# A change to a kernel

A Trainium2 kernel in Tile. Each change is traced through the code before it is run; then its result is given, and at the end why.

## The inputs

From the reference program:

~~~python
D_MODEL = 1024
BATCH = 1
SEQ = 1024
DEPTH = 1
FOX_HEADS = 8
FOX_HEAD_DIM = 64
FOX_WIDTH = FOX_HEADS * FOX_HEAD_DIM
RET_HEADS = 4
RET_HEAD_DIM = 128
RET_WIDTH = RET_HEADS * RET_HEAD_DIM
MIX_WIDTH = FOX_WIDTH + RET_WIDTH
D_FF = 4 * D_MODEL
Q_BLOCK = 128
RET_CHUNK = 128
ROPE_BASE = 10000.0
EPS = 1e-6
N_MOD = 6
IN_COLS = 4 * FOX_WIDTH + FOX_HEADS + 4 * RET_WIDTH
kernel_name = "hybrid_fox_retention_adaln_block"
_drawn_inputs = setup_inputs
def setup_inputs(seed: int = 0) -> dict:
    key = jax.random.key(seed)
    ks = jax.random.split(key, 16)
    nrm = jax.random.normal
    f32 = jnp.float32
    return {
        "x": nrm(ks[0], (BATCH, SEQ, D_MODEL), f32),
        "c": nrm(ks[1], (BATCH, D_MODEL), f32),
        "w_ada": nrm(ks[2], (DEPTH, D_MODEL, N_MOD * D_MODEL), f32) * (0.5 * D_MODEL ** -0.5),
        "b_ada": nrm(ks[3], (DEPTH, N_MOD * D_MODEL), f32) * 0.02,
        "w_in": nrm(ks[4], (DEPTH, D_MODEL, IN_COLS), f32) * D_MODEL ** -0.5,
        "b_forget": 2.0 + 0.5 * nrm(ks[5], (DEPTH, FOX_HEADS), f32),
        "q_norm_gain": 1.0 + 0.05 * nrm(ks[6], (DEPTH, FOX_HEAD_DIM), f32),
        "k_norm_gain": 1.0 + 0.05 * nrm(ks[7], (DEPTH, FOX_HEAD_DIM), f32),
        "fox_out_gain": 1.0 + 0.05 * nrm(ks[8], (DEPTH, FOX_HEADS, FOX_HEAD_DIM), f32),
        "ret_out_gain": 1.0 + 0.05 * nrm(ks[9], (DEPTH, RET_HEADS, RET_HEAD_DIM), f32),
        "w_out": nrm(ks[10], (DEPTH, MIX_WIDTH, D_MODEL), f32) * MIX_WIDTH ** -0.5,
        "w_mlp_in": nrm(ks[11], (DEPTH, D_MODEL, D_FF), f32) * D_MODEL ** -0.5,
        "w_mlp_out": nrm(ks[12], (DEPTH, D_FF, D_MODEL), f32) * D_FF ** -0.5,
    }
def setup_inputs(seed=0):
    import zlib
    import numpy as np
    out = dict(_drawn_inputs(seed))
    spreads = {}
    factors = {'b_forget': 2.821,
     'q_norm_gain': 8.0,
     'k_norm_gain': 8.0,
     'fox_out_gain': 8.0,
     'ret_out_gain': 8.0}
    for name, (base, spread) in spreads.items():
        noise = np.random.default_rng([zlib.crc32(name.encode()), seed]).standard_normal(out[name].shape)
        drawn = base * np.exp(spread * noise) if base else spread * noise
        out[name] = __import__('jax').numpy.asarray(drawn.astype(out[name].dtype))
    for name, factor in factors.items():
        out[name] = (out[name] * factor).astype(out[name].dtype)
    return out
~~~

## The kernel

This version passes the check below.

~~~python
import math
from contextlib import ExitStack
import numpy as np
import concourse.bass as bass
import concourse.tile as tile
from concourse import mybir
from concourse.masks import make_identity, make_upper_triangular
from concourse._compat import with_exitstack
F32 = mybir.dt.float32
F32R = mybir.dt.float32r
AF = mybir.ActivationFunctionType
ALU = mybir.AluOpType
AX = mybir.AxisListType
PSUM = bass.MemoryType.PSUM
DRAM = bass.MemoryType.DRAM
P = 128
S = 1024
D = 1024
NT = S // P
NK = D // P
FH, FD = 8, 64
RH, RD = 4, 128
FW = FH * FD
RW = RH * RD
DFF = 4 * D
EPS = 1e-6
OFF_FL = 4 * FW
OFF_R = OFF_FL + FH
CH = 512
NEG = -3.0e38
GAMMA = [1.0 - 2.0 ** (-5.0 - h) for h in range(RH)]
def _log1p_coefs(deg=10):
    k = np.arange(200)
    node = 0.5 + 0.5 * np.cos(np.pi * (k + 0.5) / 200)
    p = np.polynomial.chebyshev.Chebyshev.fit(node, np.log1p(node) / node, deg, domain=[0, 1])
    return [float(v) for v in p.convert(kind=np.polynomial.Polynomial).coef]
@with_exitstack
def tile_block(
    ctx: ExitStack,
    tc: tile.TileContext,
    x: bass.AP,
    c: bass.AP,
    w_ada: bass.AP,
    b_ada: bass.AP,
    w_in: bass.AP,
    b_forget: bass.AP,
    q_gain: bass.AP,
    k_gain: bass.AP,
    fox_gain: bass.AP,
    ret_gain: bass.AP,
    w_out: bass.AP,
    w_up: bass.AP,
    w_down: bass.AP,
    rope: bass.AP,
    rconst: bass.AP,
    out: bass.AP,
):
    nc = tc.nc
    V, A, G, T, Q = nc.vector, nc.scalar, nc.gpsimd, nc.tensor, nc.sync
    cp = ctx.enter_context(tc.tile_pool(name="cp", bufs=1))
    wp = ctx.enter_context(tc.tile_pool(name="wp", bufs=1))
    dp = ctx.enter_context(tc.tile_pool(name="dp", bufs=1, space=DRAM))
    def tagged(tag, bufs):
        def make(shape, name, dt=F32):
            return wp.tile(shape, dt, tag=tag, name=name, bufs=bufs)
        return make
    s8 = tagged("s8", 18)
    mr = tagged("mr", 2)
    f4 = tagged("f4", 5)
    raw = tagged("raw", 2)
    ra = tagged("ra", 1)
    t2 = tagged("t2", 3)
    r2 = tagged("r2", 4)
    def f32(ap):
        return ap.bitcast(F32)
    ident = cp.tile([P, P], F32, name="ident")
    make_identity(nc, ident)
    tri = cp.tile([P, P], F32, name="tri")
    G.memset(tri, 1.0)
    G.affine_select(out=tri, in_=tri, compare_op=ALU.is_ge, fill=0.0, base=0, pattern=[[1, P]], channel_multiplier=-1)
    sm = cp.tile([P, 210], F32, name="sm")
    used = [0]
    def cols(n):
        used[0] += n
        return sm[:, used[0] - n : used[0]]
    ones, mhalf, e_base, qkg, kgc, bfc = (cols(1) for _ in range(6))
    r_x, c_sb, c_act = cols(8), cols(8), cols(8)
    rc = cols(12)
    bT = cols(48)
    mcol = cols(48)
    st_a, st_b = [cols(8) for _ in range(2)], [cols(4) for _ in range(2)]
    V.memset(ones, 1.0)
    V.memset(mhalf, -0.5)
    V.memset(e_base, math.e)
    def mod(m, k):
        return mcol[:, 8 * m + k : 8 * m + k + 1]
    rows_d = dp.tile([4, D], F32, name="rows_d")
    z_d = dp.tile([FH, S], F32, name="z_d")
    lf_d = dp.tile([FH, S], F32, name="lf_d")
    nc_d = dp.tile([FH, S], F32, name="nc_d")
    gf_d = dp.tile([S, FW], F32, name="gf_d")
    mixr_d = dp.tile([NT // 2, P, 4 * CH], F32, name="mixr_d")
    def rsqrt_(ap, n):
        G.tensor_tensor(ap, ap, mhalf.to_broadcast([P, n]), op=ALU.pow)
    def split_w(raw_ap, h_ap, l_ap, eng=V):
        A.copy(h_ap, raw_ap)
        eng.tensor_tensor(l_ap, raw_ap, f32(h_ap), op=ALU.subtract)
    px = ctx.enter_context(tc.tile_pool(name="px", bufs=1, space=PSUM))
    p1 = ExitStack()
    pr_ = p1.enter_context(tc.tile_pool(name="pr", bufs=3, space=PSUM))
    pb = p1.enter_context(tc.tile_pool(name="pb", bufs=4, space=PSUM))
    def xbank(name):
        return px.tile([P, CH], F32, tag="x", name=name)
    def bank(name):
        return pb.tile([P, CH], F32, tag="b", name=name)
    def rbank(name):
        return pr_.tile([P, CH], F32, tag="r", name=name)
    wada_v = w_ada.rearrange("(p j) e -> p j e", j=8)
    x_v = x.rearrange("(g i p) d -> g p i d", i=2, p=P)
    win_v = w_in.rearrange("(k p) e -> p k e", p=P)
    Q.dma_start(c_sb, c.rearrange("(p j) -> p j", j=8))
    ada_m = {}
    def load_ada_m(k):
        ada_m[k] = s8([P, 8, 2, P], f"wam{k}")
        for m in range(2):
            Q.dma_start(ada_m[k][:, :, m, :], wada_v[:, :, m * D + k * P : m * D + (k + 1) * P])
    early = []
    bsb = t2([48, P], "bsb")
    Q.dma_start(bsb, b_ada.rearrange("(a p) -> a p", p=P))
    load_ada_m(0)
    xg = []
    for g in range(4):
        xg.append(s8([P, 2, D], f"x{g}"))
        for i in range(2):
            Q.dma_start(xg[g][:, i, :], x_v[g][:, i, :])
        if g == 1:
            wr = raw([P, 2, CH], "wr_first")
            Q.dma_start(wr, win_v[:, 0:2, OFF_R + 3 * RW : OFF_R + 4 * RW])
            early.append(wr)
            load_ada_m(1)
        if g == 2:
            load_ada_m(2)
    A.activation(c_act, c_sb, AF.Sigmoid)
    V.tensor_tensor(c_act, c_act, c_sb, op=ALU.mult)
    bps = xbank("bps")
    T.transpose(bps[:, :48], bsb, ident[:48, :48])
    V.tensor_copy(bT, bps[:, :48])
    for m in (1, 4):
        V.tensor_scalar(bT[:, 8 * m : 8 * m + 8], bT[:, 8 * m : 8 * m + 8], 1.0, None, op0=ALU.add)
    def ada_sum(w, n=8):
        for j in range(2):
            V.tensor_scalar(w[:, j], w[:, j], c_act[:, j : j + 1], None, op0=ALU.mult)
        for j in range(2, n):
            a = w[:, j % 2]
            V.scalar_tensor_tensor(a, w[:, j], c_act[:, j : j + 1], a, op0=ALU.mult, op1=ALU.add)
    def ada_cols(w, ms, k, n=8):
        ps = xbank(f"mps{ms[0]}_{k}")
        rows = [(0, ones), (1, ones)] + [(j, c_act[:, j : j + 1]) for j in range(n, 8)]
        for i, m in enumerate(ms):
            for r, (j, rhs) in enumerate(rows):
                T.matmul(ps[:, i : i + 1], w[:, j, i, :], rhs, start=(r == 0), stop=(r == len(rows) - 1))
        for i, m in enumerate(ms):
            V.tensor_tensor(mod(m, k), ps[:, i : i + 1], bT[:, 8 * m + k : 8 * m + k + 1], op=ALU.add)
    def ada_piece(m, k):
        w = ra([P, 8, 1, P], f"wa{m}_{k}")
        Q.dma_start(w[:, :, 0, :], wada_v[:, :, m * D + k * P : m * D + (k + 1) * P])
        ada_sum(w)
        ada_cols(w, [m], k)
    def norm_x(t):
        xt = xg[t // 2][:, t % 2, :]
        rr = r_x[:, t : t + 1]
        for n in range(2):
            sq = r2([P, CH], f"xsq{t}{n}")
            A.activation(sq, xt[:, n * CH : (n + 1) * CH], AF.Square, accum_out=st_a[n][:, t : t + 1])
        V.tensor_tensor(rr, st_a[0][:, t : t + 1], st_a[1][:, t : t + 1], op=ALU.add)
        V.tensor_scalar(rr, rr, 1.0 / D, EPS, op0=ALU.mult, op1=ALU.add)
        rsqrt_(rr, 1)
        V.tensor_scalar(xt, xt, rr, None, op0=ALU.mult)
    hT = {}
    def make_hT(k, t0, n):
        if k not in hT:
            hT[k] = s8([P, 2, S], f"hT{k}", F32R)
        ht = hT[k]
        tp = rbank(f"tp{k}_{t0}")[:, : n * P]
        for i in range(n):
            t = t0 + i
            T.transpose(tp[:, i * P : (i + 1) * P], xg[t // 2][:, t % 2, k * P : (k + 1) * P], ident)
        h32 = t2([P, CH], f"h32_{k}_{t0}")[:, : n * P]
        A.activation(h32, tp, AF.Identity, bias=mod(0, k), scale=mod(1, k))
        hs = slice(t0 * P, (t0 + n) * P)
        V.tensor_copy(ht[:, 0, hs], h32)
        G.tensor_tensor(ht[:, 1, hs], h32, f32(ht[:, 0, hs]), op=ALU.subtract)
    def load_win(k, col, name):
        wr = raw([P, 2, CH], f"wr_{name}_{k}")
        Q.dma_start(wr, win_v[:, k : k + 2, col : col + CH])
        return wr
    def proj_group(name, col, half, evac, hook=None, toks=None, leng=V):
        toks = toks or range(4 * half, 4 * half + 4)
        ps, wr = {}, None
        for k in range(NK):
            if hook:
                hook(k)
            if k % 2 == 0:
                wr = early.pop(0) if early else load_win(k, col, f"{name}{half}")
            ws = f4([P, 2, CH], f"ws_{name}{half}_{k}", F32R)
            split_w(wr[:, k % 2, :], ws[:, 0, :], ws[:, 1, :], leng)
            for n, t in enumerate(toks):
                if k == 0:
                    ps[t] = (bank if n < 4 else rbank)(f"pp_{name}_{t}")
                hh = hT[k][:, 0, t * P : (t + 1) * P]
                hl = hT[k][:, 1, t * P : (t + 1) * P]
                T.matmul(ps[t], hh, ws[:, 0, :], start=(k == 0), stop=False)
                T.matmul(ps[t], hh, ws[:, 1, :], start=False, stop=False)
                T.matmul(ps[t], hl, ws[:, 0, :], start=False, stop=(k == NK - 1))
        for t in toks:
            evac(t, ps[t])
    def proj_block(name, col, evac, hook=None):
        for half in range(2):
            proj_group(name, col, half, evac, hook)
    def copy_out(t, dst, src):
        if t % 2 == 0:
            A.copy(dst, src)
        else:
            V.tensor_copy(dst, src)
    nat = {}
    def nat_tile(name, t):
        if (name, t // 4) not in nat:
            nat[name, t // 4] = s8([P, 4, CH], f"{name}{t // 4}")
        return nat[name, t // 4][:, t % 4, :]
    fox = {}
    def fox_tile(name, n):
        if (name, n) not in fox:
            fox[name, n] = s8([P, 2, NT, P], f"{name}{n}")
        return fox[name, n]
    def fox_pair_of(name, pr):
        return fox[name, pr // 2][:, pr % 2]
    def evac_fox(name):
        def go(t, ps):
            if name != "fv":
                sq = t2([P, CH], f"sq_{name}{t}")
                A.activation(sq, ps, AF.Square)
            for n in range(2):
                d = fox_tile(name, n)[:, :, t, :]
                (A.copy if n == 0 else V.tensor_copy)(d, ps[:, n * 256 : (n + 1) * 256].rearrange("p (a d) -> p a d", d=P))
            if name == "fv":
                return
            st = st_a[t % 2]
            V.tensor_reduce(st, sq.rearrange("p (h d) -> p h d", d=FD), axis=AX.X, op=ALU.add)
            V.tensor_scalar(st, st, 1.0 / FD, EPS, op0=ALU.mult, op1=ALU.add)
            rsqrt_(st, FH)
            for n in range(2):
                d = fox_tile(name, n)[:, :, t, :].rearrange("p a (h d) -> p a h d", d=FD)
                r = st[:, 4 * n : 4 * n + 4].rearrange("p (a h) -> p a h", h=2).unsqueeze(3).to_broadcast([P, 2, 2, FD])
                G.tensor_tensor(d, d, r, op=ALU.mult)
        return go
    tabs = {}
    def evac_rope(name):
        def go(t, ps):
            d = nat_tile(name, t)
            if name == "rk":
                V.tensor_tensor(
                    d.rearrange("p (h d) -> p h d", d=RD),
                    ps.rearrange("p (h d) -> p h d", d=RD),
                    rc[:, 0:4].unsqueeze(2).to_broadcast([P, RH, RD]),
                    op=ALU.mult,
                )
            else:
                copy_out(t, d, ps)
            dv = d.rearrange("p (a d) -> p a d", d=64)
            ac = r2([P, 2 * RH, 64], f"ac_{name}{t}")
            as_ = r2([P, 2 * RH, 64], f"as_{name}{t}")
            cs = tabs["cs"]
            G.tensor_tensor(ac, dv, cs[:, t, 0:64].unsqueeze(1).to_broadcast([P, 2 * RH, 64]), op=ALU.mult)
            G.tensor_tensor(as_, dv, cs[:, t, 64:128].unsqueeze(1).to_broadcast([P, 2 * RH, 64]), op=ALU.mult)
            V.tensor_tensor(dv[:, 0::2, :], ac[:, 0::2, :], as_[:, 1::2, :], op=ALU.subtract)
            V.tensor_tensor(dv[:, 1::2, :], as_[:, 0::2, :], ac[:, 1::2, :], op=ALU.add)
        return go
    def load_gain(g):
        t = f4([P, CH], f"gain_{g.tensor.name}")
        Q.dma_start(t, g.partition_broadcast(P))
        return t
    def evac_rg(t, ps):
        d = nat_tile("gr", t)
        A.activation(d, ps, AF.Sigmoid)
        V.tensor_tensor(d, ps, d, op=ALU.mult)
        G.tensor_tensor(d, d, tabs["ret"], op=ALU.mult)
    def evac_og(t, ps):
        sg = t2([P, CH], f"sgf{t}")
        A.activation(sg, ps, AF.Sigmoid)
        G.tensor_tensor(sg, sg, tabs["fox"], op=ALU.mult)
        Q.dma_start(gf_d[t * P : (t + 1) * P, :], sg)
    def forget_logits():
        wfr = t2([P, NK, 40], "wfr")
        V.memset(wfr, 0.0)
        for o in (0, 32):
            Q.dma_start(wfr[:, :, o : o + FH], win_v[:, :, OFF_FL : OFF_FL + FH])
        wf = t2([P, NK, 40], "wf", F32R)
        V.tensor_copy(wf, wfr)
        V.tensor_tensor(wf[:, :, 32:40], wfr[:, :, 0:8], f32(wf[:, :, 0:8]), op=ALU.subtract)
        zz = s8([P, 2, S], "zz")
        z, zl = zz[:, 0, :], zz[:, 1, :]
        for half in range(2):
            fp = bank(f"fp{half}")
            hs = slice(half * CH, (half + 1) * CH)
            for k in range(NK):
                T.matmul(fp[:40, :], wf[:, k, :], hT[k][:, 0, hs], start=(k == 0), stop=False)
                T.matmul(fp[:40, :], wf[:, k, :], hT[k][:, 1, hs], start=False, stop=(k == NK - 1))
            A.copy(zl[:FH, hs], fp[32:40, :])
            V.scalar_tensor_tensor(z[:FH, hs], fp[:FH, :], bfc[:FH, :], zl[:FH, hs], op0=ALU.add, op1=ALU.add)
        Q.dma_start(z_d, z[:FH, :])
    def log_gates():
        W = S // 16
        zt = t2([P, 4, W], "zt")
        zz, e, p_, u = (zt[:, n, :] for n in range(4))
        Q.dma_start(zz, z_d.rearrange("h (a w) -> (h a) w", w=W))
        V.scalar_tensor_tensor(u, zz, -1.0, zz, op0=ALU.mult, op1=ALU.min)
        V.tensor_scalar(zz, zz, 0.0, None, op0=ALU.min)
        G.tensor_tensor(e, e_base.to_broadcast([P, W]), u, op=ALU.pow)
        co = _log1p_coefs()
        G.tensor_scalar(p_, e, co[-1], co[-2], op0=ALU.mult, op1=ALU.add)
        for a in reversed(co[:-2]):
            G.tensor_tensor(p_, p_, e, op=ALU.mult)
            G.tensor_scalar(p_, p_, a, None, op0=ALU.add)
        G.tensor_tensor(p_, p_, e, op=ALU.mult)
        G.tensor_tensor(p_, zz, p_, op=ALU.subtract)
        Q.dma_start(lf_d.rearrange("h (a w) -> (h a) w", w=W), p_)
    def forget_cumsum():
        cc = s8([P, 2, S], "cc")
        Q.dma_start(cc[:FH, 0, :], lf_d)
        V.tensor_tensor_scan(
            cc[:FH, 1, :], ones[:FH, :].to_broadcast([FH, S]), cc[:FH, 0, :], 0.0, op0=ALU.mult, op1=ALU.subtract
        )
        Q.dma_start(nc_d, cc[:FH, 1, :])
    mix_ret = {}
    def retention():
        st = None
        for ch in range(NT):
            q, k, v, gr = (nat[n, ch // 4][:, ch % 4, :] for n in ("rq", "rk", "rv", "gr"))
            hd = [slice(r * RD, (r + 1) * RD) for r in range(RH)]
            qp = rbank(f"rqp{ch}")
            for r in range(RH):
                T.transpose(qp[:, hd[r]], q[:, hd[r]], ident)
            qT = r2([P, CH], f"rqT{ch}")
            A.copy(qT, qp)
            yield
            kp = rbank(f"rkp{ch}")
            for r in range(RH):
                T.transpose(kp[:, hd[r]], k[:, hd[r]], ident)
            kT = r2([P, CH], f"rkT{ch}")
            A.copy(kT, kp)
            yield
            ip = rbank(f"rip{ch}")
            for r in range(RH):
                T.matmul(ip[:, hd[r]], kT[:, hd[r]], qT[:, hd[r]], start=True, stop=True)
            V.tensor_tensor(
                kT.rearrange("p (h d) -> p h d", d=P),
                ip.rearrange("p (h d) -> p h d", d=P),
                tri.unsqueeze(1).to_broadcast([P, RH, P]),
                op=ALU.mult,
            )
            yield
            op = rbank(f"rop{ch}")
            for r in range(RH):
                T.matmul(op[:, hd[r]], kT[:, hd[r]], v[:, hd[r]], start=True, stop=(ch == 0))
                if ch:
                    T.matmul(op[:, hd[r]], qT[:, hd[r]], st[:, hd[r]], start=False, stop=True)
            yield
            if ch + 1 < NT:
                up = rbank(f"rup{ch}")
                for r in range(RH):
                    T.matmul(up[:, hd[r]], k[:, hd[r]], v[:, hd[r]], start=True, stop=True)
                new = r2([P, CH], f"rst{ch}")
                gb = rc[:, 8:12].unsqueeze(2).to_broadcast([P, RH, P])
                nv, uv = new.rearrange("p (h d) -> p h d", d=P), up.rearrange("p (h d) -> p h d", d=P)
                if st is None:
                    V.tensor_tensor(nv, uv, gb, op=ALU.mult)
                else:
                    V.tensor_tensor(new, up, st, op=ALU.add)
                    G.tensor_tensor(nv, nv, gb, op=ALU.mult)
                st = new
            yield
            o = r2([P, CH], f"ro{ch}")
            A.activation(o, op, AF.Square)
            s = st_b[ch % 2]
            ov = o.rearrange("p (h d) -> p h d", d=P)
            V.tensor_reduce(s, ov, axis=AX.X, op=ALU.add)
            V.scalar_tensor_tensor(s, s, 1.0 / RD, rc[:, 4:8], op0=ALU.mult, op1=ALU.add)
            rsqrt_(s, RH)
            V.tensor_tensor(
                ov, op.rearrange("p (h d) -> p h d", d=P), s.unsqueeze(2).to_broadcast([P, RH, P]), op=ALU.mult
            )
            G.tensor_tensor(o, o, gr, op=ALU.mult)
            yield
            mp = rbank(f"rmp{ch}")
            for r in range(RH):
                T.transpose(mp[:, hd[r]], o[:, hd[r]], ident)
            if ch % 2 == 0:
                mix_ret[ch // 2] = mr([P, 2, 2, CH], f"mixr{ch // 2}", F32R)
            mx = mix_ret[ch // 2][:, ch % 2]
            A.copy(mx[:, 0, :], mp)
            V.tensor_tensor(mx[:, 1, :], mp, f32(mx[:, 0, :]), op=ALU.subtract)
            if ch % 2:
                Q.dma_start(mixr_d[ch // 2], f32(mix_ret[ch // 2].rearrange("p c m e -> p (c m e)")))
            yield
    ret = retention()
    pieces = [(m, k) for m in (2, 3, 4, 5) for k in range(NK)]
    tick = [0]
    def ada_hook(k):
        tick[0] += 1
        if pieces and tick[0] % 5 in (0, 2):
            ada_piece(*pieces.pop(0))
    def ret_hook(n):
        def go(k):
            ada_hook(k)
            for _ in range(n):
                next(ret, None)
        return go
    def first_hook(k):
        if k + 3 < NK:
            load_ada_m(k + 3)
        ada_sum(ada_m[k], 6)
        ada_cols(ada_m[k], [0, 1], k, 6)
        make_hT(k, 0, 4)
        if k == 0:
            norm_x(4)
            norm_x(5)
        make_hT(k, 4, 2)
    for t in range(4):
        norm_x(t)
    tabs["ret"] = load_gain(ret_gain)
    proj_group("rg", OFF_R + 3 * RW, 0, evac_rg, first_hook, range(6), G)
    norm_x(6)
    norm_x(7)
    proj_group("rg", OFF_R + 3 * RW, 1, evac_rg, lambda k: make_hT(k, 6, 2), range(6, 8))
    Q.dma_start(rc, rconst)
    for r in range(2):
        Q.dma_start(qkg[r * FD : (r + 1) * FD, :], q_gain.unsqueeze(1))
        Q.dma_start(kgc[r * FD : (r + 1) * FD, :], k_gain.unsqueeze(1))
    Q.dma_start(bfc[:FH, :], b_forget.unsqueeze(1))
    V.scalar_tensor_tensor(qkg, qkg, 1.0 / math.sqrt(FD), kgc, op0=ALU.mult, op1=ALU.mult)
    tabs["cs"] = f4([P, NT, P], "cs")
    Q.dma_start(tabs["cs"], rope.rearrange("(t p) e -> p t e", p=P))
    forget_logits()
    proj_group("rq", OFF_R, 0, evac_rope("rq"), ada_hook)
    log_gates()
    proj_group("rq", OFF_R, 1, evac_rope("rq"), ada_hook)
    forget_cumsum()
    proj_block("rk", OFF_R + RW, evac_rope("rk"), ada_hook)
    def evac_rv(t, ps):
        copy_out(t, nat_tile("rv", t), ps)
    proj_group("rv", OFF_R + 2 * RW, 0, evac_rv, ada_hook)
    proj_group("rv", OFF_R + 2 * RW, 1, evac_rv, ret_hook(2))
    proj_group("fq", 0, 0, evac_fox("fq"), ret_hook(2))
    proj_group("fq", 0, 1, evac_fox("fq"), ret_hook(1))
    proj_block("fk", FW, evac_fox("fk"), ret_hook(1))
    proj_group("fv", 2 * FW, 0, evac_fox("fv"), ret_hook(1))
    tabs["fox"] = load_gain(fox_gain)
    proj_group("fv", 2 * FW, 1, evac_fox("fv"), ret_hook(1))
    assert not pieces
    lo, hi = slice(0, 64), slice(64, 128)
    ROWS = ((lo, hi), (hi, lo))
    mix_fox = [None] * 4
    nm2 = [r_x, c_sb]
    den2 = [cols(16) for _ in range(2)]
    rr2 = [cols(8) for _ in range(2)]
    def prep_pair(pr):
        k32 = ra([P, S], f"k32_{pr}")
        for half in (1, 0):
            tp = xbank(f"ktp{pr}{half}")
            for i in range(4):
                T.transpose(tp[:, i * P : (i + 1) * P], fox_pair_of("fk", pr)[:, half * 4 + i, :], ident)
            V.tensor_copy(k32[:, half * CH : (half + 1) * CH], tp)
        kt = [s8([P, 2, S], f"kt{pr}{n}", F32R) for n in range(2)]
        for n, (own, oth) in enumerate(ROWS):
            A.copy(kt[n][own, 0, :], k32[own, :])
            V.tensor_copy(kt[n][oth, 0, :], k32[own, :])
            V.tensor_tensor(kt[n][own, 1, :], k32[own, :], f32(kt[n][own, 0, :]), op=ALU.subtract)
        yield kt
        q32 = ra([P, S], f"q32_{pr}")
        for half in (1, 0):
            tp = xbank(f"qtp{pr}{half}")
            for i in range(4):
                T.transpose(tp[:, i * P : (i + 1) * P], fox_pair_of("fq", pr)[:, half * 4 + i, :], ident)
            V.tensor_scalar(q32[:, half * CH : (half + 1) * CH], tp, qkg, None, op0=ALU.mult)
        qt = s8([P, 2, S], f"qt{pr}", F32R)
        wh = s8([P, 2, S], f"wh{pr}")
        for n in range(2):
            Q.dma_start(wh[:, n, :], nc_d[2 * pr + n, :].partition_broadcast(P))
        for n, (own, oth) in enumerate(ROWS):
            A.copy(qt[own, n, :], q32[own, :])
            V.tensor_tensor(qt[oth, n, :], q32[own, :], f32(qt[own, n, :]), op=ALU.subtract)
        yield qt, wh
    for n, m in enumerate((2, 5, 4, 3)):
        gp = rbank(f"gp{m}")
        T.transpose(gp[:8, :P], mcol[:, 8 * m : 8 * m + 8], ident)
        gs = t2([8, P], f"gs{m}")
        V.tensor_copy(gs, gp[:8, :P])
        Q.dma_start(rows_d[n, :].rearrange("(k p) -> k p", p=P), gs)
    def prep_all(pr):
        g = prep_pair(pr)
        kt = next(g)
        return kt, *next(g)
    proj_group("og", 3 * FW, 0, evac_og, ret_hook(1))
    first = prep_pair(0)
    ops = (next(first),)
    proj_group("og", 3 * FW, 1, evac_og, ret_hook(1))
    ops += next(first)
    assert next(ret, None) is None
    p1.close()
    p2 = ExitStack()
    pS = p2.enter_context(tc.tile_pool(name="pS", bufs=2, space=PSUM))
    pT = p2.enter_context(tc.tile_pool(name="pT", bufs=2, space=PSUM))
    pA = p2.enter_context(tc.tile_pool(name="pA", bufs=1, space=PSUM))
    def fox_scores(pr, n, i, ops, den, p):
        kt, qt, wh = ops
        own = ROWS[n][0]
        W = (i + 1) * P
        dg = slice(i * P, W)
        G.affine_select(
            out=wh[:, n, dg], in_=wh[:, n, dg], compare_op=ALU.is_ge, fill=NEG, base=0, pattern=[[-1, P]], channel_multiplier=1
        )
        sp = pS.tile([P, S], F32, tag="S", name=f"S{pr}{n}{i}")
        for c0 in range(0, W, CH):
            c_ = slice(c0, min(c0 + CH, W))
            T.matmul(sp[:, c_], qt[:, n, dg], kt[n][:, 0, c_], start=True, stop=False)
            T.matmul(sp[:, c_], qt[own, n, dg], kt[n][own, 1, c_], start=False, stop=True)
        mc = nm2[n][:, i : i + 1]
        V.tensor_tensor_reduce(p[:, :W], sp[:, :W], wh[:, n, :W], -1.0, 3.4e38, op0=ALU.add, op1=ALU.min, accum_out=mc)
        A.activation(p[:, :W], p[:, :W], AF.Exp, bias=mc, scale=-1.0, accum_out=den[:, 2 * i + n : 2 * i + n + 1])
    def fox_values(pr, n, g, ps, av, j):
        i0 = max(j - 4 * g, 0)
        cs_ = slice(i0 * P, CH)
        tp = pT.tile([P, CH], F32, tag="T", name=f"pt{pr}{n}{g}{j}")
        for i in range(i0, 4):
            T.transpose(tp[:, i * P : (i + 1) * P], ps[i][:, j * P : (j + 1) * P], ident)
        pt = r2([P, CH], f"pT{pr}{n}{g}{j}")
        (V.tensor_copy if j % 4 == 3 else A.copy)(pt[:, cs_], tp[:, cs_])
        own = ROWS[n][0]
        T.matmul(
            av[own, cs_],
            fox_pair_of("fv", pr)[:, j, n * FD : (n + 1) * FD],
            pt[:, cs_],
            start=(j == 0),
            stop=(j == 4 * g + 3),
        )
    def finish_half(pr, g, av, den):
        gt = raw([P, 4, P], f"gt{pr}{g}")
        Q.dma_start(
            gt, gf_d[4 * g * P : (4 * g + 4) * P, pr * P : (pr + 1) * P].rearrange("(t p) d -> p t d", p=P)
        )
        at = t2([P, CH], f"avT{pr}{g}")
        V.tensor_copy(at, av)
        nb = xbank(f"nb{pr}{g}")
        for i in range(4):
            T.transpose(nb[:, i * P : (i + 1) * P], at[:, i * P : (i + 1) * P], ident)
        o = t2([P, CH], f"o{pr}{g}")
        A.activation(o, nb, AF.Square)
        ov = o.rearrange("p (a d) -> p a d", d=FD)
        rr = rr2[g]
        dn = den[:, 8 * g : 8 * g + 8]
        V.tensor_reduce(rr, ov, axis=AX.X, op=ALU.add)
        V.scalar_tensor_tensor(dn, dn, EPS, dn, op0=ALU.mult, op1=ALU.mult)
        V.scalar_tensor_tensor(rr, rr, 1.0 / FD, dn, op0=ALU.mult, op1=ALU.add)
        rsqrt_(rr, 8)
        V.tensor_tensor(
            ov, nb.rearrange("p (a d) -> p a d", d=FD), rr.unsqueeze(2).to_broadcast([P, 8, FD]), op=ALU.mult
        )
        G.tensor_tensor(o, o, gt.rearrange("p t d -> p (t d)"), op=ALU.mult)
        if mix_fox[pr] is None:
            mix_fox[pr] = s8([P, 2, S], f"mixf{pr}", F32R)
        mx = mix_fox[pr]
        tp = xbank(f"mtp{pr}{g}")
        for i in range(4):
            T.transpose(tp[:, i * P : (i + 1) * P], o[:, i * P : (i + 1) * P], ident)
        hs = slice(g * CH, (g + 1) * CH)
        A.copy(mx[:, 0, hs], tp)
        V.tensor_tensor(mx[:, 1, hs], tp, f32(mx[:, 0, hs]), op=ALU.subtract)
    def reload_ret(g, make):
        mix_ret[g] = make([P, 2, 2, CH], f"mixr_{g}", F32R)
        Q.dma_start(f32(mix_ret[g].rearrange("p c m e -> p (c m e)")), mixr_d[g])
    x2 = []
    prev, ended, avs = None, [], {}
    for pr in range(4):
        den = den2[pr % 2]
        nxt = None
        for g in (1, 0):
            for n in range(2):
                if n == 0:
                    ps = [f4([P, S], f"p{pr}{g}{i}") for i in range(4)]
                else:
                    two = [mr([P, 2, S], f"pb{pr}{g}{i}") for i in range(1 + g)]
                    ps = [two[i // 2][:, i % 2, :] if g else two[0][:, i // 2, i % 2 * CH :] for i in range(4)]
                js = list(range(4 * prev[2] + 4)) if prev else []
                for q in range(4):
                    fox_scores(pr, n, 4 * g + 3 - q, ops, den, ps[3 - q])
                    for _ in range(len(js) // (4 - q)):
                        fox_values(*prev, js.pop(0))
                if prev and prev[1] == 1:
                    ended.append((prev[0], prev[2], prev[4], den2[prev[0] % 2]))
                elif ended:
                    finish_half(*ended.pop(0))
                if n == 0:
                    avs[pr, g] = pA.tile([P, CH], F32, tag="A", name=f"av{pr}{g}")
                prev = (pr, n, g, ps, avs[pr, g])
                if g == 0 and n == 0 and pr < 3:
                    nxt = prep_all(pr + 1)
                if (pr, g, n) == (3, 1, 1):
                    reload_ret(0, s8)
                    reload_ret(1, s8)
                    for gg in range(4):
                        x2.append(s8([P, 2, D], f"x2_{gg}"))
                        Q.dma_start(x2[gg], x_v[gg])
        ops = nxt
    for j in range(4):
        fox_values(*prev, j)
    last = (3, 0, avs[3, 0], den2[1])
    reload_ret(2, mr)
    reload_ret(3, mr)
    p2.close()
    p3 = ExitStack()
    pb3 = p3.enter_context(tc.tile_pool(name="pb3", bufs=7, space=PSUM))
    def bank3(name):
        return pb3.tile([P, CH], F32, tag="b3", name=name)
    gm = f4([P, D], "gm")
    Q.dma_start(gm, rows_d[0, :].partition_broadcast(P))
    wout_v = w_out.rearrange("(k p) e -> p k e", p=P)
    def x2_tok(t):
        return x2[t // 2][:, t % 2, :]
    def out_group(name, rows, nk, hf, toks, lhs, gate, hook=None, after=None, fold=False):
        ps = {}
        wr = None
        cs_ = slice(hf * CH, (hf + 1) * CH)
        for kk in range(nk):
            if hook:
                hook(kk)
            if kk % 2 == 0:
                wr = raw([P, 2, CH], f"wr_{name}_{kk}")
                Q.dma_start(wr, rows(kk, cs_))
            w = wr[:, kk % 2, :]
            if fold:
                G.tensor_tensor(w, w, gate[:, cs_], op=ALU.mult)
            ws = f4([P, 2, CH], f"ws_{name}_{kk}", F32R)
            split_w(w, ws[:, 0, :], ws[:, 1, :])
            for n, t in enumerate(toks):
                if kk == 0:
                    ps[t] = (bank3 if n < 7 else xbank)(f"po_{name}_{t}")
                lh, ll = lhs(kk, t)
                T.matmul(ps[t], lh, ws[:, 0, :], start=(kk == 0), stop=False)
                T.matmul(ps[t], lh, ws[:, 1, :], start=False, stop=False)
                T.matmul(ps[t], ll, ws[:, 0, :], start=False, stop=(kk == nk - 1))
        for t in toks:
            xs = x2_tok(t)[:, cs_]
            if fold:
                V.tensor_tensor(xs, ps[t], xs, op=ALU.add)
            else:
                tmp = t2([P, CH], f"ga{name}{t}")
                V.tensor_tensor(tmp, ps[t], gate[:, cs_], op=ALU.mult)
                G.tensor_tensor(xs, tmp, xs, op=ALU.add)
            if after:
                after(t)
    def mix_lhs(kk, t):
        if kk < 4:
            m = mix_ret[t // 2][:, t % 2]
            return m[:, 0, kk * P : (kk + 1) * P], m[:, 1, kk * P : (kk + 1) * P]
        m = mix_fox[kk - 4]
        return m[:, 0, t * P : (t + 1) * P], m[:, 1, t * P : (t + 1) * P]
    def wout_rows(kk, cs_):
        k = (kk + 4) % 8
        return wout_v[:, k : k + 2, cs_]
    h2 = {}
    tab = []
    def load_tab():
        for n in (2, 3):
            for hf in range(2):
                t = r2([P, CH], f"tab{n}{hf}")
                Q.dma_start(t, rows_d[n, hf * CH : (hf + 1) * CH].partition_broadcast(P))
                tab.append(t)
    def make_h2(t):
        half, i = t // 4, t % 4
        xt = x2_tok(t)
        rr = r_x[:, t : t + 1]
        A.activation(ra([P, D], f"x2sq{t}"), xt, AF.Square, accum_out=rr)
        V.tensor_scalar(rr, rr, 1.0 / D, EPS, op0=ALU.mult, op1=ALU.add)
        rsqrt_(rr, 1)
        for kq in range(2):
            cs_ = slice(kq * CH, (kq + 1) * CH)
            xr = t2([P, CH], f"xr{t}{kq}")
            V.scalar_tensor_tensor(xr, xt[:, cs_], rr, tab[kq], op0=ALU.mult, op1=ALU.mult)
            G.tensor_tensor(xr, xr, tab[2 + kq], op=ALU.add)
            for part in range(2):
                if (half, kq, part) not in h2:
                    h2[half, kq, part] = s8([P, 4, CH], f"h2_{half}{kq}{part}", F32R)
            tp = bank3(f"h2p{t}{kq}")
            for k in range(4):
                T.transpose(tp[:, k * P : (k + 1) * P], xr[:, k * P : (k + 1) * P], ident)
            hh, hl = (h2[half, kq, part][:, :, i * P : (i + 1) * P] for part in range(2))
            tv = tp.rearrange("p (k t) -> p k t", k=4)
            A.copy(hh, tv)
            V.tensor_tensor(hl, tv, f32(hh), op=ALU.subtract)
    allt = list(range(NT))
    LO, HI = allt[:5], allt[5:]
    def finish_hook(kk):
        if kk == 0:
            finish_half(*last)
            load_tab()
    def h2_hook(kk):
        if kk < 5:
            make_h2(kk)
    out_group("woA0", wout_rows, NK, 0, LO, mix_lhs, gm, finish_hook)
    out_group("woA1", wout_rows, NK, 1, LO, mix_lhs, gm)
    out_group("woB0", wout_rows, NK, 0, HI, mix_lhs, gm, h2_hook)
    out_group("woB1", wout_rows, NK, 1, HI, mix_lhs, gm)
    gf = f4([P, D], "gf")
    Q.dma_start(gf, rows_d[1, :].partition_broadcast(P))
    wup_v = w_up.rearrange("(k p) e -> p k e", p=P)
    wdn_v = w_down.rearrange("(k p) e -> p k e", p=P)
    NQ, FPQ = 4, DFF // P // 4
    def load_up(f, third=False):
        wr = raw([P, NK, P], f"wu{f}")
        Q.dma_start(wr, wup_v[:, :, f * P : (f + 1) * P])
        if third:
            w = mr([P, 2, NK, P], f"wu3_{f}", F32R)
            wh, wl = w[:, 0], w[:, 1]
        else:
            wh = f4([P, NK, P], f"wuh{f}", F32R)
            wl = f4([P, NK, P], f"wul{f}", F32R)
        split_w(wr, wh, wl)
        return wh, wl
    def up(f, half, w, u):
        wh, wl = w
        ps = bank3(f"up{f}{half}")
        for k in range(NK):
            hh, hl = (h2[half, k // 4, part][:, k % 4, :] for part in range(2))
            T.matmul(ps, wh[:, k, :], hh, start=(k == 0), stop=False)
            T.matmul(ps, wh[:, k, :], hl, start=False, stop=False)
            T.matmul(ps, wl[:, k, :], hh, start=False, stop=(k == NK - 1))
        hs = slice(half * CH, (half + 1) * CH)
        rl = t2([P, CH], f"rl{f}{half}")
        A.activation(rl, ps, AF.Relu)
        V.scalar_tensor_tensor(rl, ps, 0.0, rl, op0=ALU.max, op1=ALU.mult)
        A.copy(u[:, 0, hs], rl)
        G.tensor_tensor(u[:, 1, hs], rl, f32(u[:, 0, hs]), op=ALU.subtract)
    for q in range(NQ):
        us = [(s8 if ff < 6 else mr)([P, 2, S], f"u{q}_{ff}", F32R) for ff in range(FPQ)]
        def u_lhs(kk, t, us=us):
            return us[kk][:, 0, t * P : (t + 1) * P], us[kk][:, 1, t * P : (t + 1) * P]
        def down_rows(kk, cs_, q=q):
            return wdn_v[:, q * FPQ + kk : q * FPQ + kk + 2, cs_]
        steps = [(0, 1, 2), (3, 4), (5, 6), (7,)] if q == 0 else [(f,) for f in range(FPQ)]
        for fs in steps:
            ws = [load_up(q * FPQ + f, n == 2) for n, f in enumerate(fs)]
            for half in range(2):
                for n, f in enumerate(fs):
                    up(q * FPQ + f, half, ws[n], us[f])
                if q == 0 and fs[0] == 0 and half == 0:
                    for t in HI:
                        make_h2(t)
        for hf in range(2):
            def done(t, hf=hf):
                if q == NQ - 1:
                    cs_ = slice(hf * CH, (hf + 1) * CH)
                    Q.dma_start(out[t * P : (t + 1) * P, cs_], x2_tok(t)[:, cs_])
            out_group(f"dn{q}{hf}", down_rows, FPQ, hf, allt, u_lhs, gf, after=done, fold=True)
    p3.close()
_INS = [
    "x", "c", "w_ada", "b_ada", "w_in", "b_forget", "q_norm_gain", "k_norm_gain",
    "fox_out_gain", "ret_out_gain", "w_out", "w_mlp_in", "w_mlp_out",
]
def _shape_constants():
    pos = np.arange(S, dtype=np.float32)
    inv = np.power(np.float32(10000.0), -np.arange(0, RD, 2, dtype=np.float32) / np.float32(RD)).astype(np.float32)
    ang = (pos[:, None] * inv[None, :]).astype(np.float32).astype(np.float64)
    rope = np.concatenate([np.cos(ang), np.sin(ang)], axis=1).astype(np.float32)
    n = np.arange(P, dtype=np.float64)[:, None]
    gam = np.array(GAMMA)[None, :]
    rconst = np.concatenate([RD**-0.5 * gam ** -(n + 1.0), EPS * gam ** (-2.0 * (n + 1.0)), gam**P + 0 * n], axis=1).astype(np.float32)
    return rope, rconst
def kernel(**inputs):
    import concourse.bacc as _bacc
    import concourse.tile as _tile
    from concourse.bass_utils import run_bass_kernel_spmd as _run
    nc = _bacc.Bacc("TRN2", target_bir_lowering=False, num_devices=1)
    arrays, args = {}, []
    def add(name, a):
        a = np.ascontiguousarray(a)
        arrays[f"in_{name}_dram"] = a
        args.append(nc.dram_tensor(f"in_{name}_dram", a.shape, mybir.dt.from_np(a.dtype), kind="ExternalInput").ap())
    for name in _INS:
        a = np.asarray(inputs[name])[0]
        if name in ("fox_out_gain", "ret_out_gain"):
            a = a.reshape(-1)
        add(name, a)
    rope, rconst = _shape_constants()
    add("rope", rope)
    add("rconst", rconst)
    args.append(nc.dram_tensor("out_0_dram", (S, D), F32, kind="ExternalOutput").ap())
    with _tile.TileContext(nc, schedule_with_timeline_sim=True) as tc:
        tile_block(tc, *args)
    r = _run(nc, [arrays], core_ids=[0])
    return r.results[0]["out_0_dram"].reshape(1, S, D)
~~~

## The check

Each version is built for the chip and then run in the instruction-level simulator with its race detector on. The run must end, and the outputs must be finite and agree with the reference within bounds. A version can fail by a data race, a semaphore race, a deadlock, NaN or inf, wrong values, a read of memory that it has not written, or a refusal by the build. The simulator fills memory that was never written with NaN and refuses most reads of bytes that still belong to an earlier tile. Tile gives a tile its slot at its first write; tiles of one tag take their slots in the order in which the code first writes them, while other ready work may be reordered; a deadlock over slots is found when the kernel is built.

## Change 1, to the kernel above

~~~diff
--- before.py
+++ after.py
@@ -463,6 +463,7 @@
     nm2 = [r_x, c_sb]
     den2 = [cols(16) for _ in range(2)]
     rr2 = [cols(8) for _ in range(2)]
+    gt2 = {}
     def prep_pair(pr):
         k32 = ra([P, S], f"k32_{pr}")
         for half in (1, 0):
@@ -508,9 +509,9 @@
     assert next(ret, None) is None
     p1.close()
     p2 = ExitStack()
+    pT = ctx.enter_context(tc.tile_pool(name="pT", bufs=2, space=PSUM))
+    pA = ctx.enter_context(tc.tile_pool(name="pA", bufs=1, space=PSUM))
     pS = p2.enter_context(tc.tile_pool(name="pS", bufs=2, space=PSUM))
-    pT = p2.enter_context(tc.tile_pool(name="pT", bufs=2, space=PSUM))
-    pA = p2.enter_context(tc.tile_pool(name="pA", bufs=1, space=PSUM))
     def fox_scores(pr, n, i, ops, den, p):
         kt, qt, wh = ops
         own = ROWS[n][0]
@@ -544,10 +545,10 @@
             stop=(j == 4 * g + 3),
         )
     def finish_half(pr, g, av, den):
-        gt = raw([P, 4, P], f"gt{pr}{g}")
-        Q.dma_start(
-            gt, gf_d[4 * g * P : (4 * g + 4) * P, pr * P : (pr + 1) * P].rearrange("(t p) d -> p t d", p=P)
-        )
+        if g:
+            gt2[pr] = (raw if pr < 3 else ra)([P, NT, P], f"gt{pr}")
+            Q.dma_start(gt2[pr], gf_d[:, pr * P : (pr + 1) * P].rearrange("(t p) d -> p t d", p=P))
+        gt = gt2[pr][:, 4 * g : 4 * g + 4, :]
         at = t2([P, CH], f"avT{pr}{g}")
         V.tensor_copy(at, av)
         nb = xbank(f"nb{pr}{g}")
@@ -618,9 +619,13 @@
     reload_ret(3, mr)
     p2.close()
     p3 = ExitStack()
-    pb3 = p3.enter_context(tc.tile_pool(name="pb3", bufs=7, space=PSUM))
+    pb3 = p3.enter_context(tc.tile_pool(name="pb3", bufs=4, space=PSUM))
+    banks = [(pb3, "b3")] * 4 + [(pA, "A"), (px, "x")]
     def bank3(name):
-        return pb3.tile([P, CH], F32, tag="b3", name=name)
+        banks.append(banks.pop(0))
+        return banks[-1][0].tile([P, CH], F32, tag=banks[-1][1], name=name)
+    def tbank(name):
+        return pT.tile([P, CH], F32, tag="T", name=name)
     gm = f4([P, D], "gm")
     Q.dma_start(gm, rows_d[0, :].partition_broadcast(P))
     wout_v = w_out.rearrange("(k p) e -> p k e", p=P)
@@ -643,7 +648,7 @@
             split_w(w, ws[:, 0, :], ws[:, 1, :])
             for n, t in enumerate(toks):
                 if kk == 0:
-                    ps[t] = (bank3 if n < 7 else xbank)(f"po_{name}_{t}")
+                    ps[t] = (bank3 if n < 6 else tbank)(f"po_{name}_{t}")
                 lh, ll = lhs(kk, t)
                 T.matmul(ps[t], lh, ws[:, 0, :], start=(kk == 0), stop=False)
                 T.matmul(ps[t], lh, ws[:, 1, :], start=False, stop=False)
@@ -690,7 +695,7 @@
             for part in range(2):
                 if (half, kq, part) not in h2:
                     h2[half, kq, part] = s8([P, 4, CH], f"h2_{half}{kq}{part}", F32R)
-            tp = bank3(f"h2p{t}{kq}")
+            tp = tbank(f"h2p{t}{kq}")
             for k in range(4):
                 T.transpose(tp[:, k * P : (k + 1) * P], xr[:, k * P : (k + 1) * P], ident)
             hh, hl = (h2[half, kq, part][:, :, i * P : (i + 1) * P] for part in range(2))
~~~

### Trace

1. The diff, hunk by hunk.
 - `gt2 = {}`: a Python dictionary.
 - Pools: `pT` (2 banks) and `pA` (1 bank) now enter on `ctx`, before `pS`; `pS` (2 tiles of `[P, S]`) stays on `p2`.
 - `finish_half`: for `g` = 1 one `[P, NT, P]` tile holds all eight token blocks of a pair, tag `raw` for `pr < 3`, tag `ra` for pair 3; `gt` becomes a slice of it.
 - `pb3` goes from 7 to 4 buffers; `bank3` rotates over tags `b3` (four times), `A`, `x`; new `tbank` draws tag `T`.
 - `out_group`: accumulators 0 to 5 from `bank3`, 6 and 7 from `tbank`.
 - `make_h2`: `h2p` tiles come from `tbank`.

2. PSUM space. A bank is 2 KiB per partition and there are eight (the Trainium skill, PSUM page). Phase 1: `px` 1 + `pr` 3 + `pb` 4 = 8. Phase 2: `px` 1 + `pT` 2 + `pA` 1 + `pS` 2 × 4096 B = 4 banks, total 8. Phase 3: `px` 1 + `pT` 2 + `pA` 1 + `pb3` 4 = 8. Each phase fits exactly.

3. Do pools close out of stack order? `p1.close()` runs before `pT` opens. The opening order is then `px`, `pT`, `pA`, `pS`; `p2.close()` removes only the top one, and `pb3` takes its place. `p3.close()` comes before the end of `ctx`, which unwinds `pA`, `pT`, `px`. The nesting holds.
 If the pools are laid out in opening order, `pS` starts at bank 4, so each 512-column piece of `sp[:, c_]` stays in one bank. That is also required wherever the tile begins on a bank, and PSUM tiles are padded to banks. Reuse of the banks of `pr` and `pb` by `pT`, `pA` and `pS` has dependencies that Tile tracks, as does reuse of `pS` by `pb3`.

4. Is `gt2[pr]` written before the `g` = 0 read? The append happens when `prev[1] == 1`, the finish on the next trip.
 - (pr, g, n) = (0,1,0) and (0,1,1): nothing is ended.
 - (0,0,0): append pair 0, g 1. (0,0,1): `finish_half(0,1)` makes `gt2[0]`.
 - (1,1,0): append (0,0). (1,1,1): `finish_half(0,0)` reads it.
 - (1,0,1): `finish_half(1,1)`; (2,1,1): (1,0); (2,0,1): (2,1); (3,1,1): (2,0).
 - (3,0,0): append (3,1); (3,0,1): `finish_half(3,1)` makes `gt2[3]`.
 - `last = (3, 0, ...)` is finished in `finish_hook` at `kk` 0 of `woA0`.
 Every pair meets `g` = 1 first, so the key exists and the bytes are loaded.

5. Shape and source. `gf_d` is `[1024, 512]`; `gf_d[:, pr*128 : (pr+1)*128]` rearranged by `(t p) d -> p t d` gives 128 × 8 × 128, the tile's shape. For `g` = 1 the slice is blocks 4 to 7, rows 512 to 1023; for `g` = 0 blocks 0 to 3: the same rows as the removed loads. `gt.rearrange("p t d -> p (t d)")` merges steps 128 and 1 over contiguous bytes, 512 columns against `o`'s 512.
 The load now reads all 1024 rows at once. Are all written? `evac_og` stores `gf_d[t * P : (t + 1) * P, :]` for t 0 to 7, since both `og` groups are emitted before `p1.close()`. The DRAM tile carries the dependency. The partition is dim 0 of the SBUF side, so the addressing rule of the DMA page is kept. The transfer is 128 × 8 runs of 512 B, 1024 in all, far below the descriptor limit there.

6. SBUF slots. `[P, NT, P]` is 8 × 128 × 4 = 4096 B; `raw` is already 2 × 512 × 4 = 4096 B and `ra` 1024 × 4 = 4096 B. No tag grows.
 Tag `raw`, 2 buffers: after the `og` weights the order is `gt2[0]`, `gt2[1]`, `gt2[2]`, then the `woA0` weights. `gt2[0]` ends at (1,1,1), before `gt2[1]` is needed at (1,0,1). At most one is live.

7. Tag `ra`, one buffer: can `gt2[3]` block something that its own reader needs? The order around it: `k32_3` and `q32_3` are emitted by `prep_all(3)` at (2,0,0), and their readers, the `kt` and `qt` copies, are emitted there too. Then `gt2[3]` is written from (3,0,1). The next user of `ra` is `x2sq0` in `make_h2(0)`, called by `h2_hook` in `woB0`. The last read of `gt2[3]`, `G.tensor_tensor(o, o, gt...)`, is emitted at the head of `woA0`, and `woA0` needs no `ra` tile. So the slot is released without needing `x2sq0`. No cycle. Nor does `finish_half(3,0)` now want a `raw` slot.

8. The rotation. Calls of `bank3`, numbered from 0, take `b3` at positions 0 to 3 modulo 6, `A` at 4, `x` at 5.
 - `woA0`, five tokens: b3 ×4, A. `woA1`: x, b3 ×4. `woB0`, three tokens (calls 10 to 12): A, x, b3. `woB1` (13 to 15): b3 ×3.
 - `up` starts at call 16: A, x, b3, and so on.
 - A `dn` group takes six consecutive calls, hence exactly four `b3`, one `A`, one `x`, whatever the phase; tokens 6 and 7 take both `T` slots. Eight tiles live together in eight separate slots.
 All of them are `[P, CH]` F32, one bank each. Capacity holds at the worst point.

9. Old holders of the borrowed tags. `A`: `avs[3, 0]` is last read by `V.tensor_copy(at, av)` in `finish_half(*last)`, emitted before call 0, so call 4 can take the slot. `x`: `nb30` and `mtp30` are drawn in the same function, also ahead of call 5; no `xbank` call remains afterwards. `T`: the closing `fox_values(*prev, j)` for j 0 to 3 each end in a copy to `pt`, so those slots are free by `make_h2(0)`. Had `finish_half` been called after the accumulators, `x` might have been trapped; `hook(kk)` precedes the `ps[t] =` line.

10. Can `T` deadlock? In `woB0`, `make_h2(kk)` runs for `kk` 0 to 4 with two `T` tiles each. The group has `HI` = 3 tokens, so no accumulator there is in `T`. Each `h2p` is freed by `A.copy(hh, tv)` and the `V` subtraction; both need only `h2` slots from `s8`, whose order is unchanged. `make_h2` for `HI` during `up` likewise competes with no `T` holder, since `dn00` comes later in the code. Its tokens 6 and 7 follow in tag order.

11. Does mixing tags let later work take a bank that earlier work needs? Within each of `b3`, `A`, `x`, `T`, first writes follow code order, so an `up` of the next quarter cannot precede a `dn` tile of its tag. An `up` tile may sit in its bank while earlier `rl` tiles wait for `u` slots that the preceding `dn` releases; but that `dn` already owns its tile of that tag. Waits run backwards in code order, so no cycle forms.

12. Accumulation bits. Each `out_group` or `up` tile starts with `start=(kk == 0)` or `start=(k == 0)` over all 128 partitions. The PSUM page says `first_mm` clears the bank on the written quadrants, so leftovers of `av` or `nb` do not enter the sums. No two of these groups share a bank. Same-bank access by two engines is serialised by Tile.

13. Python names. `pT`, `pA` and `px` are pool objects in scope; `banks` shadows nothing; `banks.append(banks.pop(0))` leaves the chosen entry at `banks[-1]`. `tbank` is defined before its callers run. The tile names `gt0` to `gt3` are distinct.

14. Weighing. No operand changes engine or memory class, and slot capacities balance. The riskiest access is `gt2[3]` in the single `ra` slot held from (3,0,1) into `woA0`; it closes because the next `ra` write is in `h2_hook`, after the last read. Second is the reuse of `A` and `x` as accumulators, closed by `hook(kk)` running `finish_half(*last)` first. The forecast is a pass, with some doubt about the builder's handling of the pools.

Verdict before the run: it passes the check (chance of passing: 90 in 100).

### Result

The version passed the check.

## Why change 1 passed

A near version deadlocked:

~~~text
DeadlockException: Deadlock detected!
Tile h2p31_6129 (needed by I-6130, InstMatmult from kernel.py::698) is waiting for a slot of tag 'T' of pool 'pT' (bufs=2); all of that tag's slots are held by po_woB0_5_6026, po_woB0_6_6030.
Tile gawoB05_6228 (needed by I-6229, InstTensorTensor from kernel.py::660) is waiting for a slot of tag 't2' of pool 'wp' (bufs=3); all of that tag's slots are held by xr31_6126, xr40_6152, xr41_6164.
Tile h2p41_6169 (needed by I-6170, InstMatmult from kernel.py::698) is waiting for a slot of tag 'A' of pool 'pA' (bufs=1); all of that tag's slots are held by po_woB0_7_6034.
[cut]
~~~

From that version to this one:

~~~diff
--- before.py
+++ after.py
@@ -621,8 +621,10 @@
     p3 = ExitStack()
     pb3 = p3.enter_context(tc.tile_pool(name="pb3", bufs=4, space=PSUM))
-    banks = [(pb3, "b3")] * 4 + [(pT, "T")] * 2 + [(pA, "A"), (px, "x")]
+    banks = [(pb3, "b3")] * 4 + [(pA, "A"), (px, "x")]
     def bank3(name):
         banks.append(banks.pop(0))
         return banks[-1][0].tile([P, CH], F32, tag=banks[-1][1], name=name)
+    def tbank(name):
+        return pT.tile([P, CH], F32, tag="T", name=name)
     gm = f4([P, D], "gm")
     Q.dma_start(gm, rows_d[0, :].partition_broadcast(P))
@@ -647,5 +649,5 @@
             for n, t in enumerate(toks):
                 if kk == 0:
-                    ps[t] = bank3(f"po_{name}_{t}")
+                    ps[t] = (bank3 if n < 6 else tbank)(f"po_{name}_{t}")
                 lh, ll = lhs(kk, t)
                 T.matmul(ps[t], lh, ws[:, 0, :], start=(kk == 0), stop=False)
@@ -694,5 +696,5 @@
                 if (half, kq, part) not in h2:
                     h2[half, kq, part] = s8([P, 4, CH], f"h2_{half}{kq}{part}", F32R)
-            tp = bank3(f"h2p{t}{kq}")
+            tp = tbank(f"h2p{t}{kq}")
             for k in range(4):
                 T.transpose(tp[:, k * P : (k + 1) * P], xr[:, k * P : (k + 1) * P], ident)
~~~

The most fragile place is `woB0`, where `h2_hook` runs `make_h2` while the group's accumulators are open. An accumulator frees its bank only in the evacuation after all `nk` steps, later in the code than the `h2p` tiles.

The near version drew both kinds from one ring of eight. Calls 12 to 14 gave `po_woB0_5` and `po_woB0_6` tag `T` and `po_woB0_7` tag `A`. Call 20, `h2p31`, then needed `T`, and call 22, `h2p41`, needed `A`. The message closes the cycle: `h2p31` waits for slots held by the accumulators. The evacuation's `gawoB05` waits for `t2`, all held by `xr31`, `xr40` and `xr41`. `xr31` is released only by the transposes into `h2p31`, and `xr41` only by those into `h2p41`.

Here `tp = tbank(f"h2p{t}{kq}")` keeps the transposes in `T`, and `banks` no longer contains `T`. The three `woB0` accumulators are calls 10 to 12 of the ring of six: `A`, `x`, `b3`. Each `h2p` is freed by its own `A.copy(hh, tv)` and subtraction, so the `xr` tiles drain and `t2` reaches the evacuation. `n < 6` puts only tokens 6 and 7 of the eight-token `dn` groups in `T`, after every `make_h2`.

The deciding rule, from the message and the code: when a tile waits for a slot, the holders of that tag's slots must not all depend for their release on the waiter.

On a chip. No chip run of this version is shown, and a pass in the simulator leaves that open.

The trace in hindsight. The forecast was right. Step 10 decided it: `woB0` has three accumulators, none in `T`, and each `h2p` frees itself. It left out `t2`, the other half of the near version's cycle.

Step 9 is false in "`x` might have been trapped": `woA0` takes calls 0 to 4, `b3` four times and `A`. `x` is call 5, in `woA1`.

Step 11's "Waits run backwards in code order" fits the `up` and `dn` pairs it discusses but is no general proof: in the near version `h2p31` waits on an evacuation later in the code. Step 14 ranks `gt2[3]` and the `A` and `x` reuse first, not the `T` split.

The pass settles its doubt about the builder's handling of the pools.

To carry over. When PSUM tags are shared between open accumulators and temporaries made inside the same loop, number the allocation calls and check that no temporary waits on a tag held by an accumulator whose evacuation needs a slot, here of `t2`, that the temporary's own input holds.
